# A change to a kernel

A Trainium2 kernel in raw Bass. Each change is traced through the code before it is run; then its result is given, and at the end why.

## The inputs

From the reference program:

~~~python
D_MODEL = 1024
BATCH = 1
SEQ = 512
DEPTH = 2
CHUNK = 64
N_EVEN = (DEPTH + 1) // 2
N_ODD = DEPTH // 2
RMS_EPS = 1e-6
ROPE_THETA = 10000.0
DN_HEADS = 4
DN_DK = 128
DN_DV = 128
DN_CONV = 4
DN_QK = DN_HEADS * DN_DK
DN_V = DN_HEADS * DN_DV
DIFF_HEADS = 4
DIFF_HD = 64
DIFF_QK = DIFF_HEADS * 2 * DIFF_HD
DIFF_V = DIFF_HEADS * 2 * DIFF_HD
Q_BLOCK = 128
IN0_SPLITS = (3 * DN_QK if DN_QK == DN_V else 2 * DN_QK + DN_V, DN_HEADS, DN_HEADS, DN_V, DIFF_QK, DIFF_QK, DIFF_V)
IN0_WIDTH = sum(IN0_SPLITS)
MIX0_OUT = DN_V + DIFF_V
CA_HEADS = 16
CA_HD = D_MODEL // CA_HEADS
CA_LEFT_CHUNKS = 8
REL_CLIP = 256
D_FF = 2816
FFN_CONV = 3
kernel_name = "hybrid_deltanet_diffattn_chunkband_convffn"
_drawn_inputs = setup_inputs
def setup_inputs(seed: int = 0) -> dict:
    key = jax.random.key(seed)
    ks = iter(jax.random.split(key, 40))
    def nrm(shape, scale):
        return jax.random.normal(next(ks), shape, jnp.float32) * scale
    def gain(shape):
        return 1.0 + nrm(shape, 0.02)
    dt = jnp.exp(jax.random.uniform(next(ks), (N_EVEN, DN_HEADS), jnp.float32, math.log(1e-3), math.log(1e-1)))
    return {
        "x": nrm((BATCH, SEQ, D_MODEL), 1.0),
        "even_norm_mix": gain((N_EVEN, D_MODEL)),
        "even_w_in": nrm((N_EVEN, D_MODEL, IN0_WIDTH), D_MODEL ** -0.5),
        "even_dn_conv": nrm((N_EVEN, DN_CONV, 2 * DN_QK + DN_V), DN_CONV ** -0.5),
        "even_dn_A_log": jnp.log(jax.random.uniform(next(ks), (N_EVEN, DN_HEADS), jnp.float32, 1.0, 16.0)),
        "even_dn_dt_bias": dt + jnp.log(-jnp.expm1(-dt)),
        "even_dn_norm": gain((N_EVEN, DN_DV)),
        "even_diff_lambda": nrm((N_EVEN, 4, DIFF_HD), 0.1),
        "even_diff_subln": gain((N_EVEN, 2 * DIFF_HD)),
        "even_w_out": nrm((N_EVEN, MIX0_OUT, D_MODEL), MIX0_OUT ** -0.5),
        "odd_norm_mix": gain((N_ODD, D_MODEL)),
        "odd_w_qkv": nrm((N_ODD, D_MODEL, 3 * CA_HEADS * CA_HD), D_MODEL ** -0.5),
        "odd_rel_bias": nrm((N_ODD, CA_HEADS, 2 * REL_CLIP + 1), 0.2),
        "odd_w_out": nrm((N_ODD, CA_HEADS * CA_HD, D_MODEL), (CA_HEADS * CA_HD) ** -0.5),
        "ffn_norm": gain((DEPTH, D_MODEL)),
        "ffn_w_in": nrm((DEPTH, D_MODEL, 2 * D_FF), D_MODEL ** -0.5),
        "ffn_conv_w": nrm((DEPTH, FFN_CONV, D_FF), FFN_CONV ** -0.5),
        "ffn_conv_b": nrm((DEPTH, D_FF), 0.01),
        "ffn_w_out": nrm((DEPTH, D_FF, D_MODEL), D_FF ** -0.5),
        "final_norm": gain((D_MODEL,)),
    }
def setup_inputs(seed=0):
    import zlib
    import numpy as np
    out = dict(_drawn_inputs(seed))
    spreads = {}
    factors = {'even_dn_norm': 6.875,
     'even_diff_subln': 4.756,
     'odd_norm_mix': 8.0,
     'odd_rel_bias': 3.428,
     'ffn_norm': 3.089,
     'ffn_conv_b': 8.0,
     'final_norm': 2.828}
    for name, (base, spread) in spreads.items():
        noise = np.random.default_rng([zlib.crc32(name.encode()), seed]).standard_normal(out[name].shape)
        drawn = base * np.exp(spread * noise) if base else spread * noise
        out[name] = __import__('jax').numpy.asarray(drawn.astype(out[name].dtype))
    for name, factor in factors.items():
        out[name] = (out[name] * factor).astype(out[name].dtype)
    return out
~~~

## The kernel

This version passes the check below. Parts that the changes do not touch are left out, as marked.

~~~python
import math
from contextlib import ExitStack
import numpy as np
import concourse.bass as bass
from concourse import mybir
F32 = mybir.dt.float32
R32 = mybir.dt.float32r
ALU = mybir.AluOpType
ACT = mybir.ActivationFunctionType
P = 128
S = 512
NB = S // P
D = 1024
KD = D // P
# ... lines 15 to 25 left out
GLEN = 640
# ... lines 27 to 30 left out
C_Q, C_K, C_V, C_AB, C_GATE, C_FQ, C_FK, C_FV = 0, 512, 1024, 1536, 1544, 2056, 2568, 3080
PV_EVEN, PV_FFN, PV_ODD, PV_FIN, PV_DNC, PV_DNN, PV_SUB = 0, 8, 24, 32, 40, 88, 89
PV_CW = (P, 2 * P)
# ... lines 34 to 37 left out
C_WIDTH = 8 * P + 3 * S
def constants():
# ... lines 40 to 53 left out
    cos, sin = np.cos(ang).T, np.sin(ang).T
# ... lines 55 to 62 left out
DN_JOBS = [[(f"{n}{h}", h + 2 * b) for n, b in _DN if p or n not in ("oc", "ro") for h in (0, 1)] for p in (0, 1)]
DN_POST = [("oc0", 2), ("oc1", 3), ("ro0", 2), ("ro1", 3)]
ROPE_JOBS = [("rot_q", 0), ("rot_k", 1)]
DIFF_JOBS = [(f"s{j}", j % 2) for j in range(8)] + [("ro", 2), ("vt", 3)] + [(f"t{b}", 2) for b in range(4)] \
    + [("oc", 2), ("pv", 3)] + ROPE_JOBS
DIFF_POST = [("ro", 2)]
# ... lines 69 to 74 stand in the diff
    def __init__(self):
        self.base, self.at = {}, [0] * 4
    def phase(self, name, jobs, times):
        self.base[name] = (list(self.at), jobs)
        for _, b in jobs:
            self.at[b] += times
    def use(self, phase, job, i):
        base, jobs = self.base[phase]
        b = dict(jobs)[job]
# ... lines 84 to 90 stand in the diff
    BANK.phase(f"dn{_p}", DN_JOBS[_p], 1)
BANK.phase("dn2", DN_POST, 1)
BANK.phase("rope", ROPE_JOBS, 1)
for _i in range(NH):
    BANK.phase(f"diff{_i}", [j for j in DIFF_JOBS if (_i or j[0] != "ro") and (_i < NH - 1 or j not in ROPE_JOBS)], 1)
BANK.phase(f"diff{NH}", DIFF_POST, 1)
BANK.phase("norm1", NORM_JOBS, 1)
BANK.phase("norm2", NORM_JOBS, 1)
BANK.phase("odd", ODD_JOBS, NPAIR)
BANK.phase("norm3", NORM_JOBS, 1)
BANK.phase("norm4", NORM_JOBS[:1], 1)
BANK.phase("yt", XT_JOBS, 1)
TURN = {ic: n for n, ic in enumerate([(i, c) for p in (0, 1) for i, c in
# ... lines 104 to 110 left out
UNIT = {}
# ... lines 112 to 116 left out
def build(nc, T, out):
    ctx = ExitStack()
    with ctx:
        def sb(name, shape, dt=F32, where=ctx):
            return where.enter_context(nc.sbuf_tensor(name, shape, dt))
        sems = {}
        def sem(name):
            if name not in sems:
                sems[name] = ctx.enter_context(nc.semaphore(name))
            return sems[name]
        place = ExitStack()
        xs = sb("x_start", [P, KD, S], F32, place)
# ... lines 129 to 136 left out
        mh = sb("mh", [P, KD, S], R32)
        ml = sb("ml", [P, KD, S], R32)
        raw = [sb(f"raw{s}", [P, 2048]) for s in (0, 1)]
        wh = [sb(f"wh{s}", [P, 2048], R32) for s in (0, 1)]
        wl = [sb(f"wl{s}", [P, 2048], R32) for s in (0, 1)]
        cst = sb("cst", [P, C_WIDTH])
        pv = sb("pv", [P, 3 * P])
# ... lines 144 to 175 left out
        ident, ones, triu = cblk(C_ID), cblk(C_ONE), cblk(C_TRIU)
# ... lines 177 to 183 left out
        xin = sb("xin", [P, NB, D], F32, start)
        prow = sb("prow", [P, 3, P], F32, start)
# ... lines 186 to 199 left out
        gh, gc, eg, be, nr, vn, st = [], [], [], [], [], [], []
# ... lines 201 to 216 left out
        oh = sb("oh", [P, KD, S], R32, mixer)
        ol = sb("ol", [P, KD, S], R32, mixer)
# ... lines 219 to 263 left out
        acc = [ctx.enter_context(nc.psum_tensor(f"acc{n}", [P, S], F32)) for n in range(4)]
        R = [ctx.enter_context(nc.psum_tensor(f"R{n}", [P, S], F32)) for n in range(4)]
        block = ctx.enter_context(nc.Block())
        def full(eng, phase, job, i):
            b, n = BANK.use(phase, job, i)
            eng.wait_ge(sem(f"R{b}_full"), n + 1)
            return R[b]
        def free(ins, phase, job, i):
            b, _ = BANK.use(phase, job, i)
            ins.then_inc(sem(f"R{b}_read"), 1)
        def read(eng, phase, job, i):
            b, n = BANK.use(phase, job, i)
            eng.wait_ge(sem(f"R{b}_read"), n + 1)
        def settled(eng, *waits):
            values = [v if isinstance(v, int) else eng.to_reg(v) for _, v in waits]
            eng.wait_ge(sem("cst_in"), 16)
# ... lines 280 to 289 left out
        ONE = KD * P
        def units_split_act(act, s, g, n=2 * ONE):
            act.wait_ge(sem(f"raw_full{s}"), 32 * (g + 1))
            if not (isinstance(g, int) and g == 0):
                act.wait_ge(sem(f"tile_full{s}"), 2 * g)
            nc.scalar.activation(wh[s][:, 0:n], raw[s][:, 0:n], ACT.Copy).then_inc(sem(f"w_head{s}"), 1)
        def units_split_dve(dve, s, g, n=2 * ONE):
            dve.wait_ge(sem(f"w_head{s}"), g + 1)
            nc.vector.tensor_tensor(wl[s][:, 0:n], raw[s][:, 0:n], wh[s][:, 0:n].bitcast(F32),
                                    ALU.subtract).then_inc(sem(f"w_tail{s}"), 1)
        def half_split_act(act, s, g):
            act.wait_ge(sem(f"raw_full{s}"), 32 * (g + 1))
            act.wait_ge(sem(f"tile_full{s}"), 2 * g)
            nc.scalar.activation(wh[s][:, 0:ONE], raw[s][:, 0:ONE], ACT.Copy).then_inc(sem(f"half_head{s}"), 1)
            nc.scalar.activation(wh[s][:, ONE:], raw[s][:, ONE:], ACT.Copy).then_inc(sem(f"w_head{s}"), 1)
        def half_split_dve(dve, s, g, half_, n):
            if half_ == 0:
                dve.wait_ge(sem(f"half_head{s}"), n + 1)
            else:
                dve.wait_ge(sem(f"w_head{s}"), g + 1)
            w = slice(half_ * ONE, (half_ + 1) * ONE)
            nc.vector.tensor_tensor(wl[s][:, w], raw[s][:, w], wh[s][:, w].bitcast(F32), ALU.subtract)\
                .then_inc(sem(f"w_tail{s}" if half_ else f"half_tail{s}"), 1)
        def rest_split_act(act):
            nc.scalar.activation(wh[1][:, ONE:], raw[1][:, ONE:], ACT.Copy).then_inc(sem("rest_head"), 1)
        def rest_split_dve(dve, n):
            dve.wait_ge(sem("rest_head"), n + 1)
            nc.vector.tensor_tensor(wl[1][:, ONE:], raw[1][:, ONE:], wh[1][:, ONE:].bitcast(F32),
                                    ALU.subtract).then_inc(sem("rest_tail"), 1)
        @block.sync
        def _(sp):
            def load(s, g, pieces):
                if not (isinstance(g, int) and g == 0):
                    sp.wait_ge(sem(f"w_tail{s}"), g)
                for dst, src in pieces:
                    sp.dma_start(dst, src).then_inc(sem(f"raw_full{s}"), 16)
            def pair(s, w, c0, c1):
                v = raw[s][:, :].rearrange("p (t k n) -> p t k n", t=2, k=KD)
                wv = w.rearrange("(k p) n -> p k n", p=P)
                return [(v[:, 0, :, :], wv[:, :, bass.ds(c0, P)]), (v[:, 1, :, :], wv[:, :, bass.ds(c1, P)])]
            def one(s, w, c0):
                v = raw[s][:, 0:KD * P].rearrange("p (k n) -> p k n", k=KD)
                wv = w.rearrange("(k p) n -> p k n", p=P)
                return [(v[:, 0:4, :], wv[:, 0:4, bass.ds(c0, P)]), (v[:, 4:8, :], wv[:, 4:8, bass.ds(c0, P)])]
            def down(s, w, j0, count, c0):
                v = raw[s][:, 0:count * P].rearrange("p (k n) -> p k n", k=count)
# ... lines 336 to 342 stand in the diff
            w0 = T["even_w_in"][0]
            for p in (0, 1):
                for h in (0, 1):
# ... lines 346 to 358 stand in the diff
                load(1, i + UNIT["diff"], one(1, w0, i * P + C_FV))
            def out_proj(w, base, n):
                for i in (0, 1):
                    for s in (0, 1):
                        if (i, s) == (1, 1):
                            sp.wait_ge(sem("rest_tail"), n + 1)
                        load(s, i + base, pair(s, w, i * 512 + 256 * s, i * 512 + 256 * s + P))
            def mlp_loads(layer):
                wi, wo = T["ffn_w_in"][layer], T["ffn_w_out"][layer]
                for n, (j0, count) in enumerate(HALVES):
                    with sp.Fori(0, count // 2) as i:
                        for s in (0, 1):
                            c = i * 256 + (j0 + s) * P
                            load(s, i + UNIT[f"in{layer}{n}"], pair(s, wi, c, c + FF))
# ... lines 373 to 384 left out
            for k in range(KD):
                read(sp, "yt", f"x{k}", 0)
                sp.dma_start(ov[:, :, k, :], ob[k % 2][:, :, :]).then_inc(sem(f"out_done{k % 2}"), 16)
            for s in (0, 1):
                sp.wait_ge(sem(f"out_done{s}"), 16 * KD // 2)
        @block.gpsimd
        def _(pool):
            def pdma(dst, src):
                pool.dma_start(dst, src).then_inc(sem("p_in"), 16)
# ... lines 394 to 414 left out
            pool.wait_ge(sem("m_tail"), KD)
            pool.dma_start(rb, T["odd_rel_bias"][0]).then_inc(sem("rb_in"), 16)
# ... lines 417 to 428 left out
                    pool.tensor_tensor(blk(e["A"]), blk(e["N"]), rows(cblk(C_M16)), ALU.mult).then_inc(sem(f"A_E{h}"), 1)
# ... lines 430 to 460 left out
            def load_bias(m, head):
                row = gscr[bass.ds(head, 1), :, :]
                for p0, p1, n in ((0, 64, 448), (64, P, S)):
                    src = bass.AP(tensor=row.tensor, offset=row.offset + (127 + p0 * (GLEN - 1)),
                                  ap=[[GLEN - 1, p1 - p0], [1, n]])
                    pool.dma_start(gb[m][p0:p1, 0:n], src).then_inc(sem(f"gb_full{m}"), 16)
# ... lines 467 to 478 left out
        def _(pe):
            def job(phase, name, i, first=True):
                b, n = BANK.use(phase, name, i)
                if not (isinstance(n, int) and n == 0):
                    pe.wait_ge(sem(f"R{b}_read"), n)
                return R[b]
            def done(ins, phase, name, i):
                b, _ = BANK.use(phase, name, i)
                ins.then_inc(sem(f"R{b}_full"), 1)
            HEADS = (True, True)
            def features(s, g, mov, tiles=2, kn=KD, norm=None, ready=None, halves=None):
                last_form = (True, False) if norm is not None or ready is not None else (False, True)
                forms = (HEADS, (not last_form[0], not last_form[1]), last_form)
                ws = [w[s][:, 0:tiles * kn * P].rearrange("p (t k n) -> p t k n", t=tiles, k=kn) for w in (wh, wl)]
                if not (isinstance(g, int) and g == 0):
                    pe.wait_ge(sem(f"acc_free{s}"), 2 * g)
                for t in range(tiles):
                    for k0 in range(0, kn, 4):
                        ks = range(k0, min(k0 + 4, kn))
                        done_ = 0
                        for form in forms:
                            if t == 0 and k0 == 0 and form == HEADS:
                                if halves is None:
                                    pe.wait_ge(sem(f"w_head{s}"), g + 1)
                                else:
                                    pe.wait_ge(sem(f"half_head{s}"), halves + 1)
                            if t == 0 and k0 == 0 and not form[0]:
                                if halves is None:
                                    pe.wait_ge(sem(f"w_tail{s}"), g + 1)
                                else:
                                    pe.wait_ge(sem(f"half_tail{s}"), halves + 1)
                            if t == 1 and k0 == 0 and halves is not None and form == HEADS:
# ... lines 511 to 518 stand in the diff
                                if norm is not None and s == 0 and t == 0 and not form[1]:
                                    pe.wait_ge(sem("m_tail"), KD * norm + k + 1)
                                if ready is not None and t == 0 and form == HEADS:
                                    ready("head", k)
                                if ready is not None and t == 0 and not form[1]:
                                    ready("tail", k)
                                last = nc.tensor.matmul(acc[2 * s + t][:, :], ws[0 if form[0] else 1][:, t, k, :],
                                                        mov[0 if form[1] else 1][:, k, :],
                                                        start=form == HEADS and k == 0,
                                                        stop=form == last_form and k == kn - 1)
                                done_ += 1
                                if done_ == 3 * len(ks) and k == kn - 1:
                                    last.then_inc(sem(f"tile_full{s}"), 3 - tiles)
                                if done_ % 3 == 0:
                                    yield
            def both(a, b):
                yield from a
                yield from b
            def run(gen, n=1000):
                for _ in range(n):
                    if next(gen, 0) == 0:
                        return
# ... lines 541 to 544 left out
                return last
            def norm_sums(n):
                pe.wait_ge(sem("ssum"), 9 * n + 9)
                r = job(f"norm{n}", "col", 0)
                done(token_sums(r, 0, ssum), f"norm{n}", "col", 0)
            def norm_rows(n):
# ... lines 551 to 571 stand in the diff
                r = job("ab", "ab", 0)
                for b in range(NB):
                    t = slice(b * P, (b + 1) * P)
                    for k in range(KD):
                        nc.tensor.matmul(r[:, b * 16:b * 16 + 16], mh[:, k, t], abx[:, k, :],
                                         start=(k == 0), stop=False)
                        last = nc.tensor.matmul(r[:, b * 16:b * 16 + 8], ml[:, k, t], abx[:, k, 0:8],
                                                start=False, stop=(k == KD - 1))
                done(last, "ab", "ab", 0)
            def dn_units(g):
                return both(features(0, g, (mh, ml)), features(1, g, (mh, ml)))
            def attn_units(g):
                return both(features(0, g, (mh, ml)), features(1, g, (mh, ml), tiles=1))
# ... lines 585 to 604 left out
            def dn_pair(p, fill):
                ph = f"dn{p}"
                def each(name, h, a, b, tr=False):
# ... lines 608 to 614 left out
                    done(last, ph, f"{name}{h}", 0)
                def step(groups, name, a, b, reads=(), need=()):
                    for h in (0, 1):
                        for s_, v_ in need:
                            pe.wait_ge(sem(f"{s_}{h}"), v_)
                        for n in reads:
                            read(pe, ph, f"{n}{h}", 0)
                        e = d[h]
                        each(name, h, e[a], triu if b == "triu" else e[b] if b else None, tr=b is None)
                    give(fill, groups)
                for h in (0, 1):
                    pe.wait_ge(sem(f"sqk{h}"), p + 1)
                    r = job(ph, f"sq_c{h}", 0)
                    token_sums(r, 0, d[h]["sqq"])
# ... lines 629 to 634 stand in the diff
                    r = job(ph, f"gcol{h}", 0)
                    nc.tensor.matmul(r[:, 0:NB], triu, gh[h][:, :], start=True, stop=True)
                    done(nc.tensor.matmul(r[:, NB:2 * NB], ones, gh[h][:, :], start=True, stop=True), ph, f"gcol{h}", 0)
                give(fill, 4)
                spread(p, "rk", "sqk", "dk", p)
                if p:
# ... lines 641 to 709 left out
            def scores(ph, i, b, n):
# ... lines 711 to 715 left out
                for step, (x_, y) in enumerate(((0, 0), (0, 1), (1, 0))):
                    for m in (0, 1):
                        ins = nc.tensor.matmul(r[m][:, w], qs[x_][half[m], b * P:(b + 1) * P], ks[y][half[m], w],
# ... lines 719 to 813 left out
            def out_terms(base, parts, ready, rest):
                forms = (HEADS, (False, True), (True, False))
                for n, heads in enumerate(parts):
                    for s, t in ((0, 0), (0, 1), (1, 0), (1, 1)):
                        ws = [w[s][:, :].rearrange("p (t k n) -> p t k n", t=2, k=KD) for w in (wh, wl)]
                        done_ = 0
                        for form in forms:
                            if n == 0 and t == 0 and form == HEADS:
                                pe.wait_ge(sem(f"w_head{s}"), base + 1)
                                pe.wait_ge(sem(f"acc_free{s}"), 2 * base)
                            if n == 0 and t == 0 and not form[0]:
                                pe.wait_ge(sem(f"w_tail{s}"), base + 1)
# ... lines 826 to 829 left out
                            for k in heads:
# ... lines 831 to 834 left out
                                ins = nc.tensor.matmul(acc[2 * s + t][:, :], ws[0 if form[0] else 1][:, t, k, :],
                                                       (oh if form[1] else ol)[:, k, :], start=form == HEADS and k == 0,
                                                       stop=form == (True, False) and k == KD - 1)
                                if form == (True, False) and k == KD - 1:
                                    ins.then_inc(sem(f"tile_full{s}"), 1)
# ... lines 840 to 842 left out
            def mlp_layer(layer, norm):
                for n, (j0, count) in enumerate(HALVES):
                    g0 = UNIT[f"in{layer}{n}"]
                    if n == 0:
                        first = features(0, g0, (mh, ml), norm=norm)
                        run(first, KD)
                        norm_sums(norm)
                        run(first, 4)
                        norm_rows(norm)
                        run(first)
                        run(features(1, g0, (mh, ml)))
                    with pe.Fori(1 if n == 0 else 0, count // 2) as i:
                        for s in (0, 1):
                            run(features(s, i + g0, (mh, ml)))
                    g0 = UNIT[f"ff{layer}{n}"]
                    before = 12 * n + JF * layer
                    def products(g, src=None):
                        for s in (0, 1):
                            run(features(s, g, (ah, al), tiles=1, kn=count, ready=src))
# ... lines 862 to 871 stand in the diff
            def chained(*gens):
                for g in gens:
                    yield from g
            def heads_wait(part, k):
                pe.wait_ge(sem(f"oc_{part}" if k < NH else f"o_{part}"), k % NH + 1)
            out0 = UNIT["out0"]
            fill = chained(dn_units(1), dn_units(2), dn_units(3), *(attn_units(UNIT["diff"] + i) for i in range(NH)),
                           out_terms(out0, (range(6), (6,)), heads_wait, 1))
# ... lines 880 to 886 left out
                if i < NH - 1:
                    upto(fill, 120 + 24 * (i + 1) + AHEAD)
                else:
                    give(fill, 4)
                diff_sums(i)
            give(fill, 100)
# ... lines 893 to 899 stand in the diff
            norm_sums(2)
            run(first, 4)
            norm_rows(2)
            run(first)
            with pe.Fori(0, NPAIR - 1) as i:
                odd_pair(i, attn_units(i + (UNIT["odd"] + 1)))
            def pairs_wait(part, k):
                if part == "head":
                    pe.wait_ge(sem("o_head"), NH + k + 1)
                else:
                    read(pe, "odd", "pv", k)
            out1 = UNIT["out1"]
# ... lines 912 to 918 stand in the diff
                r = job("yt", f"x{k}", 0)
                pe.wait_ge(sem("x_gain"), k + 1)
                for b in range(NB):
                    last = nc.tensor.transpose(r[:, b * P:(b + 1) * P], x[:, k, b * P:(b + 1) * P], ident)
                done(last, "yt", f"x{k}", 0)
        @block.scalar
        def _(act):
            A = nc.scalar.activation
            def x_tile(norm, k, s):
                g = pv[:, bass.ds(k + PV_NORM[norm], 1)]
                if norm < 4:
                    A(dyn(mh, k), dyn(x, k), ACT.Copy, scale=g).then_inc(sem("m_head"), 1)
                settled(act, ("ssum", k + max(9 * norm, 1)))
                A(sq[s][:, :], dyn(x, k), ACT.Square).then_inc(sem("sq_full"), 1)
                if norm == 4:
                    settled(act, ("sq_full", k + (KD * norm + 1)))
                    A(dyn(x, k), dyn(x, k), ACT.Copy, scale=g).then_inc(sem("x_gain"), 1)
            def norm_roots(n):
                if n:
                    act.wait_ge(sem("rstd"), n)
                r = full(act, f"norm{n}", "col", 0)
                free(A(sdc[:, :], r[:, 0:NB], ACT.Sqrt, bias=epsc[:, :], scale=1.0 / D), f"norm{n}", "col", 0)
            def adma(dst, src):
                act.dma_start(dst, src).then_inc(sem("pa_in"), 16)
            def rows_in(src, r0):
                adma(prow[r0:r0 + src.shape[0], 0, :], src)
            v = "(k p) -> k p"
            rows_in(T["even_norm_mix"][0].rearrange(v, p=P), PV_EVEN)
            for l in (0, 1):
                rows_in(T["ffn_norm"][l].rearrange(v, p=P), PV_FFN + 8 * l)
            rows_in(T["odd_norm_mix"][0].rearrange(v, p=P), PV_ODD)
            rows_in(T["final_norm"].rearrange(v, p=P), PV_FIN)
            rows_in(T["even_dn_conv"][0].rearrange("t (k p) -> (t k) p", p=P), PV_DNC)
            rows_in(T["even_dn_norm"], PV_DNN)
# ... lines 953 to 969 stand in the diff
            def silu(i, c, dst):
                n = TURN[i, c]
                act.wait_ge(sem("conv"), 4 * n + 4)
                A(dst, cta[n % 2][:, :], ACT.Silu).then_inc(sem("silu"), 1)
            def qk_evac(p):
                for h in (0, 1):
# ... lines 976 to 979 left out
                    if p:
                        full(act, f"dn{p - 1}", f"rq{h}", 0)
                    for n, src in (("sqq", "qT"), ("sqk", "kT")):
                        A(e[n], e[src], ACT.Square).then_inc(sem(f"{n}{h}"), 1)
# ... lines 984 to 992 left out
            def stack(ph, i):
                for n, (name, src) in enumerate((("q", aq), ("k", ak)) if ph == "diff" else (("q", o_aq), ("k", o_ak))):
# ... lines 995 to 998 left out
                    A((qs, ks)[n][0], src[:, :], ACT.Copy).then_inc(sem(name + "_head"), 1)
# ... lines 1000 to 1006 left out
            def dn_pair(p, evac):
# ... lines 1008 to 1020 left out
                for h in (0, 1):
                    e = d[h]
                    act.wait_ge(sem(f"dm{h}"), p + 1)
                    A(e["decN"], e["decN"], ACT.Exp, scale=-1.0).then_inc(sem(f"eN{h}"), 1)
# ... lines 1025 to 1047 left out
            first = qk_evac(0)
# ... lines 1049 to 1051 left out
            A(abt[1][:, :, :], abt[1][:, :, :], ACT.Exp, scale=-1.0).then_inc(sem("ab_e"), 1)
            A(abt[2][:, :, :], abz[:, :, 4:8], ACT.Exp, scale=-1.0).then_inc(sem("ab_e"), 1)
# ... lines 1054 to 1065 left out
            def diff_head(i):
# ... lines 1067 to 1090 left out
                for k in ((), (0, 1), (2, 3), ())[i]:
                    act.wait_ge(sem("om"), k + 1)
                    A(oh[:, k, :], om[:, k, :], ACT.Copy).then_inc(sem("oc_head"), 1)
# ... lines 1094 to 1107 left out
                A(nq[:, 0, :], nq[:, 0, :], ACT.Sqrt, scale=1.0 / P).then_inc(sem("root_od"), 1)
            def diff_round(i):
                read(act, f"diff{i + 1}", "ro", 0)
                A(oh[:, NH + i, :], osb[:, :], ACT.Copy).then_inc(sem("o_head"), 1)
            def odd_pair(i, evac):
# ... lines 1113 to 1142 left out
                A(dyn(oh, i), R[3][:, :], ACT.Copy).then_inc(sem("o_head"), 1)
# ... lines 1144 to 1157 left out
            def mlp(layer, norm_after, last):
                for n, (j0, count) in enumerate(HALVES):
                    g0 = UNIT[f"in{layer}{n}"]
                    base = 11 * layer + 6 * n
                    with act.Fori(0, count // 2) as i:
                        for s in (0, 1):
                            j = 2 * i + (j0 + s)
                            settled(act, (f"acc_free{s}", 2 * i + (2 * g0 + 1)))
                            A(cta[s][:, :], cb[s][:, ALPHA - 2:ALPHA - 2 + S], ACT.Identity,
                              bias=pv[:, bass.ds(j + (PV_CB + JF * layer), 1)],
                              scale=pv[:, bass.ds(j + PV_CW[layer], 1)]).then_inc(sem("mtap"), 1)
                            act.wait_ge(sem(f"mconv{s}"), 2 * i + (2 * base + 2))
                            A(sl[s][:, :], cta[s][:, :], ACT.Silu).then_inc(sem("msilu"), 1)
                            settled(act, ("prod", 2 * i + (2 * base + s + 1)))
                            A(dyn(ah, 2 * i + s), pd[s][:, :], ACT.Copy).then_inc(sem("a_head"), 1)
# ... lines 1173 to 1200 left out
        def _(dve):
            V = nc.vector
            step = sem("dve_step")
            def norm_rstd(n):
                if n:
                    read(dve, f"norm{n}", "col", 0)
# ... lines 1207 to 1212 left out
                V.tensor_tensor(blk(sq[0][:, :]), rows(ident), cols(rcol[:, :]), ALU.mult).then_inc(sem("diag"), 1)
                r = full(dve, f"norm{n}", "row", 0)
                free(V.tensor_copy(rstd[:, :], r[:, :]), f"norm{n}", "row", 0)
                read(dve, f"norm{n}", "row", 0)
            def x_tail(norm, k):
                dve.wait_ge(sem("m_head"), k + (KD * norm + 1))
# ... lines 1219 to 1245 stand in the diff
                g = 4 * p + (1, 2, 3)[c]
                buf, to = cb[n % 2], cta[n % 2]
                if part == 0:
                    dve.wait_ge(sem(f"tile_full{h}"), g)
                    if n:
                        dve.wait_ge(sem("conv"), 4 * n)
                    V.tensor_tensor(buf[:, ALPHA:ALPHA + S], acc[2 * h + c % 2][:, :], rstd[:, :], ALU.mult)\
                        .then_inc(sem(f"acc_free{h}"), 1)
                    dve.wait_ge(sem(f"acc_free{h}"), g)
                for tap in (0, 1) if part == 0 else (2, 3):
                    at = PV_DNC + 12 * tap + 4 * c + i
                    o = ALPHA - 3 + tap
                    if tap == 0:
                        if n >= 2:
                            dve.wait_ge(sem("silu"), n - 1)
                        ins = V.tensor_scalar(to[:, :], buf[:, o:o + S], pv[:, at:at + 1], None, ALU.mult)
                    else:
                        dve.wait_ge(sem("conv"), 4 * n + tap)
                        ins = V.scalar_tensor_tensor(out=to[:, :], in0=buf[:, o:o + S], scalar=pv[:, at:at + 1],
                                                     in1=to[:, :], op0=ALU.mult, op1=ALU.add)
                    ins.then_inc(sem("conv"), 1)
            def half_splits(s, g):
                dve.wait_ge(sem(f"w_head{s}"), g + 1)
                for n in (0, 1):
                    w = slice(n * ONE, (n + 1) * ONE)
                    ins = V.tensor_tensor(wl[s][:, w], raw[s][:, w], wh[s][:, w].bitcast(F32), ALU.subtract)
                    if n:
                        ins.then_inc(sem(f"w_tail{s}"), 1)
# ... lines 1274 to 1291 left out
            def both_tails(ph, i):
                for name, src, (head, tail) in (("q", aq if ph == "diff" else o_aq, qs),
                                                ("k", ak if ph == "diff" else o_ak, ks)):
                    dve.wait_ge(sem(name + "_head"), (i if ph == "diff" else i + NH) + 1)
                    V.tensor_tensor(tail, src[:, :], head.bitcast(F32), ALU.subtract).then_inc(sem(name + "_tail"), 1)
# ... lines 1297 to 1300 left out
            def value_evac(dst, g, last):
# ... lines 1302 to 1304 left out
                V.tensor_tensor(dst[:, :], acc[2][:, :], rstd[:, :], ALU.mult).then_inc(sem("acc_free1"), 2)
            def odd_evac(i, g):
# ... lines 1307 to 1312 left out
                yield V.tensor_tensor(o_ak[:, :], acc[1][:, :], rstd[:, :], ALU.mult).then_inc(sem("acc_free0"), 1)
# ... lines 1314 to 1317 left out
            def rope(i):
                ph = f"diff{i - 1}" if i else "rope"
                for n, (name, dst) in enumerate((("rot_q", aq), ("rot_k", ak))):
# ... lines 1321 to 1324 left out
                    V.tensor_tensor(dst[:, :], dst[:, :], qc[n][:, :], ALU.add).then_inc(sem("roped"), 1)
            def own(ins, name, n):
                ins.then_inc(sem(name), 1)
# ... lines 1328 to 1344 left out
            def dn_pair(p, evac, pieces):
# ... lines 1346 to 1414 left out
                for h in (0, 1):
                    e = d[h]
                    read(dve, ph, f"At{h}", 0)
                    V.tensor_tensor(blk(e["U"]), rows(ident), blk(e["At"]), ALU.subtract).then_inc(sem(f"U0{h}"), 1)
# ... lines 1419 to 1455 left out
                for b in range(NB - 1):
                    for h in (0, 1):
                        r = full(dve, ph, f"kv{b}{h}", 0)
                        if b == 0:
                            ins = V.tensor_copy(st[h][:, :], r[:, 0:P])
                        else:
                            read(dve, ph, f"kv{b - 1}{h}", 0)
                            ins = V.scalar_tensor_tensor(out=st[h][:, :], in0=st[h][:, :],
# ... lines 1464 to 1481 left out
            first = qk_evac(0)
# ... lines 1483 to 1487 left out
            def chain(ins):
                n_step[0] += 1
                ins.then_inc(step, 1)
# ... lines 1491 to 1494 left out
            ins = V.tensor_tensor(abz[:, :, :], abz[:, :, :], parts[:, :, 1, :], ALU.add)
# ... lines 1496 to 1535 left out
            def diff_head(i):
# ... lines 1537 to 1597 left out
                V.tensor_tensor(blk(osd[:, :]), rows(ident), cols(nq[:, 1, :]), ALU.mult).then_inc(sem("do_diff"), 1)
# ... lines 1599 to 1606 left out
            def odd_pair(i, evac):
# ... lines 1608 to 1634 left out
                full(dve, "odd", "pv", i)
                dve.wait_ge(sem("o_head"), i + (NH + 1))
                free(V.tensor_tensor(dyn(ol, i), R[3][:, :], dyn(oh, i).bitcast(F32), ALU.subtract), "odd", "pv", i)
                next(evac, 0)
            def out_proj(base, norm):
                for i in (0, 1):
                    for s in (0, 1):
                        for t in (0, 1):
                            k = 4 * i + (2 * s + t)
                            dve.wait_ge(sem(f"tile_full{s}"), 2 * i + (2 * base + t + 1))
                            if norm == 1:
                                dve.wait_ge(sem("x_back"), 16 * KD // 2)
# ... lines 1647 to 1654 stand in the diff
                            x_tail(norm, 4 * i + (2 * s + t))
            def mlp(layer, norm_after, last):
                for n, (j0, count) in enumerate(HALVES):
                    g0 = UNIT[f"in{layer}{n}"]
                    base = 11 * layer + 6 * n
                    with dve.Fori(0, count // 2) as i:
                        for s in (0, 1):
                            j = 2 * i + (j0 + s)
                            w0 = PV_CW[layer]
                            dve.wait_ge(sem(f"tile_full{s}"), 2 * i + (2 * g0 + 1))
                            V.tensor_tensor(cb[s][:, ALPHA:ALPHA + S], acc[2 * s][:, :], rstd[:, :], ALU.mult)\
                                .then_inc(sem(f"acc_free{s}"), 1)
                            dve.wait_ge(sem("mtap"), 2 * i + (2 * base + s + 1))
                            for tap in (1, 2):
                                if tap == 2:
                                    dve.wait_ge(sem(f"mconv{s}"), 2 * i + (2 * base + 1))
# ... lines 1671 to 1678 left out
                            dve.wait_ge(sem("msilu"), 2 * i + (2 * base + s + 1))
                            dve.wait_ge(sem(f"acc_free{s}"), 2 * i + (2 * g0 + 2))
                            V.tensor_tensor(pd[s][:, :], ur[s][:, :], sl[s][:, :], ALU.mult).then_inc(sem("prod"), 1)
                            dve.wait_ge(sem("a_head"), 2 * i + (2 * base + s + 1))
                            V.tensor_tensor(dyn(al, 2 * i + s), pd[s][:, :], dyn(ah, 2 * i + s).bitcast(F32),
                                            ALU.subtract).then_inc(sem("a_tail"), 1)
# ... lines 1685 to 1742 left out
~~~

## The check

Each version is built for the chip and then run in the instruction-level simulator with its race detector on. The run must end, and the outputs must be finite and agree with the reference within bounds. A version can fail by a data race, a semaphore race, a deadlock, NaN or inf, wrong values, a read of memory that it has not written, or a refusal by the build. The simulator fills memory that was never written with NaN and refuses most reads of bytes that still belong to an earlier tile. The race detector takes semaphore waits and drains, with what follows from them, as order. Queue order serves between TensorE's matmuls and transposes, except in the row-tile case below; on another engine it does not order a compute instruction's write after an earlier compute instruction's read, whatever the distance. It also counts as data races, when nothing orders them, two engines on one PSUM bank and 32-partition quadrant, reads included; two matmuls from different row tiles of one tiling mode into one bank and quadrant; and two Pool instructions in which different Q7 cores both read or both write the same 16 partitions, the cores being counted from each operand's start partition. A wait on an engine's compute instruction covers its earlier compute instructions. Most reads of SBUF or PSUM bytes last written under another tensor's name are refused, padding included.

## Change 1, to the kernel above

~~~diff
--- before.py
+++ after.py
@@ -69,6 +69,7 @@
 ODD_JOBS = [(f"s{j}", j % 2) for j in range(8)] + [("vt", 2), ("t0", 2), ("t1", 2), ("t20", 2), ("t21", 3), ("t30", 2),
                                                   ("t31", 3), ("pv", 3)]
 XT_JOBS = [(f"x{k}", k % 4) for k in range(KD)]
+XIN_JOBS = [("pv", 3)] + [(f"x{k}", k % 4) for k in range(4, KD)]
 NORM_JOBS = [("col", 1), ("row", 0)]
 AB_JOBS = [("ab", 3)]
 class Bank:
@@ -84,7 +85,7 @@
         mine = [n for n, bank in jobs if bank == b]
         return b, base[b] + len(mine) * i + mine.index(job)
 BANK = Bank()
-BANK.phase("xt", XT_JOBS, 1)
+BANK.phase("xt", XIN_JOBS, 1)
 BANK.phase("ab", AB_JOBS, 1)
 BANK.phase("norm0", NORM_JOBS[1:], 1)
 for _p in (0, 1):
@@ -336,7 +337,7 @@
                 wv = w[j0 * P:(j0 + count) * P, :].rearrange("(k p) n -> p k n", p=P)
                 h = count // 2
                 return [(v[:, 0:h, :], wv[:, 0:h, bass.ds(c0, P)]), (v[:, h:count, :], wv[:, h:count, bass.ds(c0, P)])]
-            sp.dma_start(cst[:, 0:P], T["consts"][:, 0:P]).then_inc(sem("cst_in"), 16)
+            sp.dma_start(cst[:, 0:2 * P], T["consts"][:, 0:2 * P]).then_inc(sem("cst_in"), 16)
             xv = T["x"][0].rearrange("(b p) d -> p b d", p=P)
             for b in range(NB):
                 sp.dma_start(xin[:, b, :], xv[:, b, :]).then_inc(sem(f"x_in{b}"), 16)
@@ -346,13 +347,12 @@
                     c = (2 * p + h) * P
                     load(h, 2 * p, pair(h, w0, c + C_Q, c + C_K))
                 if p == 0:
-                    sp.dma_start(cst[:, P:], T["consts"][:, P:]).then_inc(sem("cst_rest"), 16)
+                    sp.dma_start(cst[:, 2 * P:], T["consts"][:, 2 * P:]).then_inc(sem("cst_rest"), 16)
                 for h in (0, 1):
                     c = (2 * p + h) * P
                     load(h, 2 * p + 1, pair(h, w0, c + C_V, c + C_GATE))
                 if p == 0:
-                    for k in range(4):
-                        read(sp, "xt", f"x{k + 4}", 0)
+                    sp.wait_ge(sem("x_copied"), KD)
                     sp.dma_start(xscr, xs[:, :, :]).then_inc(sem("x_kept"), 16)
             with sp.Fori(0, NH) as i:
                 load(0, i + UNIT["diff"], pair(0, w0, i * P + C_FQ, i * P + C_FK))
@@ -511,8 +511,8 @@
                                 pe.wait_ge(sem(f"w_head{s}"), g + 1)
                             if t == 1 and k0 == 0 and halves is not None and not form[0]:
                                 pe.wait_ge(sem(f"w_tail{s}"), g + 1)
-                            if norm == 0 and t == 0 and k0 == 0 and form == HEADS:
-                                pe.wait_ge(sem("pv_copied"), 2)
+                            if isinstance(g, int) and g == 0 and k0 == 0 and form == HEADS:
+                                pe.wait_ge(sem("x_copied"), 2 * s + t + 1)
                             for k in ks:
                                 if norm is not None and s == 0 and t == 0 and form == HEADS:
                                     pe.wait_ge(sem("m_head"), KD * norm + k + 1)
@@ -551,21 +551,28 @@
                 pe.wait_ge(sem("diag"), n + 1)
                 r = job(f"norm{n}", "row", 0)
                 done(nc.tensor.matmul(r[:, :], ones, sq[0][:, :], start=True, stop=True), f"norm{n}", "row", 0)
+            def x_bank(k):
+                return acc[k] if k < 4 else job("xt", f"x{k}", 0)
+            def x_transposes(k, b):
+                last = nc.tensor.transpose(x_bank(k)[:, b * P:(b + 1) * P], xin[:, b, k * P:(k + 1) * P], ident)
+                if b == NB - 1 and k < 4:
+                    last.then_inc(sem("xa_full"), 1)
+                if b == NB - 1 and k >= 4:
+                    done(last, "xt", f"x{k}", 0)
             pe.wait_ge(sem("cst_in"), 16)
             for b in range(NB):
                 pe.wait_ge(sem(f"x_in{b}"), 16)
-            for k in range(KD):
-                r = job("xt", f"x{k}", 0)
-                for b in range(NB):
-                    last = nc.tensor.transpose(r[:, b * P:(b + 1) * P], xin[:, b, k * P:(k + 1) * P], ident)
-                done(last, "xt", f"x{k}", 0)
-                if k == 3:
+                for k in range(KD - 1):
+                    x_transposes(k, b)
+                if b == 1:
                     pe.wait_ge(sem("pa_in"), 16 * 8)
-                    nc.tensor.transpose(acc[0][:, 0:90], prow[0:90, 0, :], cst[0:90, 0:90]).then_inc(sem("pv_full"), 1)
-            pe.wait_ge(sem("p_in"), 16 * 6)
-            for t, n in ((1, 110), (2, 66)):
-                last = nc.tensor.transpose(acc[1][:, t * P:t * P + n], prow[0:n, t, :], cst[0:n, 0:n])
-            last.then_inc(sem("pv_full"), 1)
+                    pe.wait_ge(sem("p_in"), 16 * 6)
+                    r = job("xt", "pv", 0)
+                    for t, n in enumerate((90, 110, 66)):
+                        last = nc.tensor.transpose(r[:, t * P:t * P + n], prow[0:n, t, :], cst[0:n, 0:n])
+                    done(last, "xt", "pv", 0)
+            for b in range(NB):
+                x_transposes(KD - 1, b)
             def ab_tokens():
                 pe.wait_ge(sem("ab_split"), 1)
                 pe.wait_ge(sem("m_tail"), KD)
@@ -629,6 +636,8 @@
                     done(token_sums(r, NB, d[h]["sqk"]), ph, f"sq_c{h}", 0)
                 if p:
                     post_sums(p - 1)
+                if p == 0:
+                    pe.wait_ge(sem("cst_rest"), 16)
                 for h in (0, 1):
                     pe.wait_ge(sem(f"gbc{h}"), p + 1)
                     each("grow", h, d[h]["gbc"], triu)
@@ -862,10 +871,10 @@
                     products(g0, lambda part, k: pe.wait_ge(sem(f"a_{part}"), before + k + 1))
                     with pe.Fori(1, 4) as i:
                         products(i + g0)
-            first = both(features(0, 0, (mh, ml), norm=0), features(1, 0, (mh, ml)))
-            run(first, KD)
-            pe.wait_ge(sem("cst_rest"), 16)
+            first = both(features(0, 0, (mh, ml), norm=0, halves=0), features(1, 0, (mh, ml)))
+            run(first, KD + 4)
             norm_rows(0)
+            run(first, 4)
             run(first, KD)
             ab_tokens()
             run(first)
@@ -893,7 +902,7 @@
             diff_rows(NH - 1)
             run(out_terms(out0, ((), (7,)), heads_wait, 1))
             for s in (0, 1):
-                run(features(s, out0 + 1, (oh, ol), halves=0))
+                run(features(s, out0 + 1, (oh, ol), halves=1 - s))
             mlp_layer(0, 1)
             first = both(features(0, UNIT["odd"], (mh, ml), norm=2), features(1, UNIT["odd"], (mh, ml), tiles=1))
             run(first, KD)
@@ -912,7 +921,7 @@
             odd_pair(NPAIR - 1, out_terms(out1, (range(KD - 1),), pairs_wait, 2))
             run(out_terms(out1, ((), (KD - 1,)), pairs_wait, 2))
             for s in (0, 1):
-                run(features(s, out1 + 1, (oh, ol), halves=1))
+                run(features(s, out1 + 1, (oh, ol), halves=2 - s))
             mlp_layer(1, 3)
             norm_sums(4)
             for k in range(KD):
@@ -953,17 +962,31 @@
             rows_in(T["even_diff_subln"], PV_SUB)
             act.dma_start(abw[:, :, :], T["even_w_in"][0].rearrange("(k p) n -> p k n", p=P)[:, :, C_AB:C_AB + 8])\
                 .then_inc(sem("abw_in"), 16)
-            for b in range(NB):
+            def row_squares(b):
                 act.wait_ge(sem(f"x_in{b}"), 16)
                 A(xsq[:, b, :], xin[:, b, :], ACT.Square, accum_out=ss0[:, b:b + 1]).then_inc(sem("sq_full"), 2)
+            def first_head(k):
+                if k < 4:
+                    act.wait_ge(sem("xa_full"), k + 1)
+                    r = acc[k]
+                else:
+                    r = full(act, "xt", f"x{k}", 0)
+                A(mh[:, k, :], r[:, :], ACT.Copy, scale=pv[:, k:k + 1]).then_inc(sem("m_head"), 1)
+            for b in range(NB - 1):
+                row_squares(b)
+            read(act, "xt", "pv", 0)
+            for k in range(4):
+                first_head(k)
+            act.wait_ge(sem("raw_full0"), 16)
+            nc.scalar.activation(wh[0][:, 0:ONE], raw[0][:, 0:ONE], ACT.Copy).then_inc(sem("half_head0"), 1)
+            row_squares(NB - 1)
+            for k in range(4, KD):
+                first_head(k)
+            act.wait_ge(sem("raw_full0"), 32)
+            nc.scalar.activation(wh[0][:, ONE:], raw[0][:, ONE:], ACT.Copy).then_inc(sem("w_head0"), 1)
             act.wait_ge(sem("zeros"), 3)
             act.wait_ge(sem("sq_full"), 2 * NB)
             A(sdc[:, :], ss0[:, :], ACT.Sqrt, bias=epsc[:, :], scale=1.0 / D).then_inc(sem("root0"), 1)
-            units_split_act(act, 0, 0)
-            act.wait_ge(sem("pv_copied"), 1)
-            for k in range(KD):
-                read(act, "xt", f"x{k}", 0)
-                A(mh[:, k, :], xs[:, k, :], ACT.Copy, scale=pv[:, k:k + 1]).then_inc(sem("m_head"), 1)
             units_split_act(act, 1, 0)
             act.wait_ge(sem("abw_in"), 16)
             A(abx[:, :, 0:8], abw[:, :, :], ACT.Copy).then_inc(sem("ab_head"), 1)
@@ -1219,27 +1242,39 @@
                 V.scalar_tensor_tensor(out=dyn(ml, k), in0=dyn(x if norm else xs, k), scalar=pv[:, bass.ds(k + PV_NORM[norm], 1)],
                                        in1=dyn(mh, k).bitcast(F32), op0=ALU.mult, op1=ALU.subtract)\
                     .then_inc(sem("m_tail"), 1)
-            for k in range(KD):
-                r = full(dve, "xt", f"x{k}", 0)
-                free(V.tensor_copy(xs[:, k, :], r[:, :]), "xt", f"x{k}", 0)
-                if k == 3:
-                    dve.wait_ge(sem("pv_full"), 1)
-                    V.tensor_copy(pv[:, 0:90], acc[0][:, 0:90]).then_inc(sem("pv_copied"), 1)
-            units_split_dve(dve, 0, 0)
-            dve.wait_ge(sem("pv_copied"), 1)
-            x_tail(0, 0)
-            dve.wait_ge(sem("pv_full"), 2)
-            for t, n in ((1, 110), (2, 66)):
-                ins = V.tensor_copy(pv[:, t * P:t * P + n], acc[1][:, t * P:t * P + n])
-            ins.then_inc(sem("pv_copied"), 1)
-            for k in range(1, KD):
-                x_tail(0, k)
+            def first_tail(k):
+                dve.wait_ge(sem("m_head"), k + 1)
+                r = acc[k] if k < 4 else full(dve, "xt", f"x{k}", 0)
+                V.scalar_tensor_tensor(out=ml[:, k, :], in0=r[:, :], scalar=pv[:, k:k + 1], in1=mh[:, k, :].bitcast(F32),
+                                       op0=ALU.mult, op1=ALU.subtract).then_inc(sem("m_tail"), 1)
+            def keep(k):
+                b = BANK.use("xt", f"x{k}", 0)[0] if k >= 4 else 0
+                ins = V.tensor_copy(xs[:, k, :], (acc[k] if k < 4 else R[b])[:, :])
+                ins.then_inc(sem("x_copied"), 1)
+            r = full(dve, "xt", "pv", 0)
+            for t, n in enumerate((90, 110, 66)):
+                ins = V.tensor_copy(pv[:, t * P:t * P + n], r[:, t * P:t * P + n])
+            free(ins, "xt", "pv", 0)
+            read(dve, "xt", "pv", 0)
+            first_tail(0)
+            keep(0)
+            first_tail(1)
+            first_tail(2)
+            half_split_dve(dve, 0, 0, 0, 0)
+            first_tail(3)
+            keep(1)
+            for k in range(4, KD):
+                first_tail(k)
+            half_split_dve(dve, 0, 0, 1, 0)
+            keep(2)
+            keep(3)
+            for k in range(4, KD):
+                keep(k)
             norm_rstd(0)
             units_split_dve(dve, 1, 0)
             dve.wait_ge(sem("ab_head"), 1)
             V.tensor_tensor(abx[:, :, 8:16], abw[:, :, :], abx[:, :, 0:8].bitcast(F32), ALU.subtract)\
                 .then_inc(sem("ab_split"), 1)
-            dve.wait_ge(sem("pv_copied"), 2)
             V.tensor_scalar(sub8[:, :], pv[:, PV_SUB:PV_SUB + 1], 1.0 - LAM_INIT, None, ALU.mult).then_inc(step, 1)
             def conv(i, c, part):
                 n, p, h = TURN[i, c], i // 2, i % 2
@@ -1647,8 +1682,8 @@
                             V.tensor_tensor(dyn(x, k), dyn(x, k), acc[2 * s + t][:, :], ALU.add)\
                                 .then_inc(sem(f"acc_free{s}"), 1)
                         if i == 0:
-                            half_split_dve(dve, s, base + 1, 0, norm // 2)
-                            half_split_dve(dve, s, base + 1, 1, norm // 2)
+                            half_split_dve(dve, s, base + 1, 0, norm // 2 + 1 - s)
+                            half_split_dve(dve, s, base + 1, 1, norm // 2 + 1 - s)
                         else:
                             units_split_dve(dve, s, i + (base + 1))
                         for t in (0, 1):
~~~

### Trace

1. Hunks in order.
- XIN_JOBS is new: pv on bank 3, then x4..x7 on banks 0..3. Phase "xt" uses it.
- The cst load splits at 2P. The x store on sync waits `x_copied` >= 8.
- In `features`, the `pv_copied` wait becomes `x_copied` >= 2s+t+1 for g = 0.
- PE transposes go to acc[0..3] for k<4 (`xa_full`) and to R0..R3 for k>=4. pv goes to R3. The `cst_rest` wait moves into `dn_pair`.
- First features use `halves=0`. Later `halves` become 1-s and 2-s, with matching indices in the vector `out_proj`.
- ACT: row squares, `first_head`, and two half casts of raw[0] behind `raw_full0` 16 and 32.
- DVE: pv copies, `first_tail`, `keep`, half splits. The old `free(V.tensor_copy(xs...))` loop is gone.

2. Bank arithmetic. `phase` records `list(self.at)` and adds 1 per job. After "xt", at = [1,1,1,2], where the old code gave [2,2,2,2]. Inside "xt": pv is (3,0), x4 (0,0), x5 (1,0), x6 (2,0), x7 (3,1). "ab" is then (3,2), and norm0 "row" is (0,1).

3. PE start. Do the row-by-row transposes block? For b=0..3, k=0..6, `job` has n=0 for x4..x6, so there is no wait. After b=1, PE waits `pa_in` 128; eight `rows_in` calls give 128. The pv job also has n=0. x7 comes after the loop and waits R3_read >= 1. DVE supplies it with `free(ins, "xt", "pv", 0)`, after `full` on pv. The x7 transposes therefore start after the pv copies have read R3. No block here.

4. Is pv defined before use? DVE copies 90, 110 and 66 columns, then waits R3_read >= 1 itself. ACT also does `read(act, "xt", "pv", 0)` before using pv as scale. Both reads are covered. The transposes use ident from cst[:,0:P] under `cst_in`.

5. acc bank sharing. ACT reads acc[k] after `xa_full` >= k+1. DVE `first_tail(k)` waits `m_head` >= k+1, so ACT has finished with that bank. Features then write acc[2s+t] after `x_copied` >= 2s+t+1. The keeps run in order 0,1,2,3, each after its own `first_tail`, and a wait on an engine's compute instruction covers its earlier compute instructions. No collision in acc.

6. R0..R3 reads. DVE waits R{b}_full and `m_head` before `first_tail(k)`; `keep(k)` follows on the same engine. ACT is done with the bank by then. PSUM operands are legal on both engines, one tensor per instruction from PSUM.

7. Half casts. `act.wait_ge(sem("raw_full0"), 16)` guards raw[0][:, 0:ONE], while `load` issues two DMAs that each add 16 to that semaphore. The Trainium skill's DMA page says completion is not FIFO and that two DMAs in flight on one semaphore can mix their increments. So 16 need not mean that the first piece landed. This is a real ordering weakness. Whether this run reports it depends on how the two copies' increments are modelled, which the printed lines do not settle.

8. `half_head0` now counts 1 for the first unit, then one per out projection. So s=0 needs n = 1 and 2, and s=1 needs 0 and 1. `halves=1-s`, `2-s` and `norm // 2 + 1 - s` give exactly these.

9. PE progress to norm_rows(0). `run(first, KD + 4)` takes 8 yields for tile 0 and 4 for tile 1's first four k. Tile 1's tail forms need `w_tail0` >= 1, from `half_split_dve(dve, 0, 0, 1, 0)`, which needs `w_head0` from ACT after `first_head(7)`. Those depend only on x7, so PE gets through.

10. Now the banks' release. Question: who increments R{b}_read for x4..x7? The removed block did, with `free(..., "xt", f"x{k}", 0)`. In its place, `keep` has only `ins.then_inc(sem("x_copied"), 1)`. It computes `b` but uses it only to choose R[b]. `first_tail` increments `m_tail`; `first_head` increments `m_head` and calls `full`, never `free`. The single "xt" release printed in the new code is pv's, on bank 3.

11. Follow to the consumer. `norm_rows(0)` waits `diag` >= 1, then calls `job("norm0", "row", 0)` with (0,1): `pe.wait_ge(sem("R0_read"), 1)`. R0_read is 0, since x4 was R0's only job and nothing released it. PE stops.

12. Can anything else raise R0_read? The next release on bank 0 is DVE's `free(V.tensor_copy(rstd...), "norm0", "row", 0)` in `norm_rstd(0)`, behind `full`, R0_full >= 2. R0_full is 1 from x4; the second increment is the row matmul on the blocked PE. PE waits for DVE and DVE for PE. Left-out lines are unchanged, and in the passing kernel bank 0's count of 2 came from the two removed frees, so no spare increment is indicated.

13. Had that wait passed, "ab" needs R3_read >= 2 with only pv's 1, the same gap on bank 3. The x store itself uses `x_copied` >= 8, which DVE does reach, so it does not block.

14. Remaining place: `cst_rest` moves to `dn_pair(0)` before `grow` and `gcol`, which use triu. The ones block at P:2P is now in the first load, so `norm_rows` has its operand under `cst_in`; that needs C_ONE = 1, and that line is left out.

15. Weighing. The missing release of x4..x7 stops PE and DVE on every schedule at the first norm's row broadcast. The shared `raw_full0` wait comes earlier but is only a possible report, so it ranks second as a semaphore race. The forecast is a deadlock.

Verdict before the run: it deadlocks (chance of passing: 3 in 100).

### Result

The version failed with a semaphore race.

~~~text
SemaphoreRace: Activation (I-5257) waits for semaphore $105 raw_full0 >= 16, which can be met by SP (I-57) (incremented it to 16) and also by SP (I-58) (incremented it to 32): on hardware the wait may pass after either.
~~~

## Trying a fix

Step 7 found this race: Activation's raw_full0 >= 16 can be met by either SP copy, I-57 or I-58. The cast must count both, 32. Steps 10 to 13 found the unreleased x4 to x7; `keep` must free those banks, and the x store must wait for that.

~~~diff
--- before.py
+++ after.py
@@ -353,5 +353,6 @@
                     load(h, 2 * p + 1, pair(h, w0, c + C_V, c + C_GATE))
                 if p == 0:
-                    sp.wait_ge(sem("x_copied"), KD)
+                    for k in range(4, KD):
+                        read(sp, "xt", f"x{k}", 0)
                     sp.dma_start(xscr, xs[:, :, :]).then_inc(sem("x_kept"), 16)
             with sp.Fori(0, NH) as i:
@@ -978,5 +979,5 @@
             for k in range(4):
                 first_head(k)
-            act.wait_ge(sem("raw_full0"), 16)
+            act.wait_ge(sem("raw_full0"), 32)
             nc.scalar.activation(wh[0][:, 0:ONE], raw[0][:, 0:ONE], ACT.Copy).then_inc(sem("half_head0"), 1)
             row_squares(NB - 1)
@@ -1249,7 +1250,9 @@
                                        op0=ALU.mult, op1=ALU.subtract).then_inc(sem("m_tail"), 1)
             def keep(k):
-                b = BANK.use("xt", f"x{k}", 0)[0] if k >= 4 else 0
-                ins = V.tensor_copy(xs[:, k, :], (acc[k] if k < 4 else R[b])[:, :])
-                ins.then_inc(sem("x_copied"), 1)
+                if k < 4:
+                    V.tensor_copy(xs[:, k, :], acc[k][:, :]).then_inc(sem("x_copied"), 1)
+                else:
+                    b, _ = BANK.use("xt", f"x{k}", 0)
+                    free(V.tensor_copy(xs[:, k, :], R[b][:, :]), "xt", f"x{k}", 0)
             r = full(dve, "xt", "pv", 0)
             for t, n in enumerate((90, 110, 66)):
~~~

Both raw copies now count before either half is cast, and the next load waits w_tail0, so no later increment can meet the wait. The frees bring the R reads to 1, 1, 1 and 2, matching the phase bases; x_copied stops at 4, the highest count PE needs. The later keeps cover the earlier ones for the store. The left-out constant offsets and the reuse of xin's bytes remain the risk, but a pass is likelier. Chance of passing: 77 in 100.

The patched version passed the check.

The pass confirms that waiting for both copies ends the reported race. The patched version was not run on a chip. It adds more order than needed: the first half's cast reads one copy's bytes yet now waits for two, so its overlap with the second copy is given up, and the later wait for 32 is idle. The try's "must count both" is too strict: a semaphore of its own for the first copy would let the first cast wait for that copy alone. No run shows the deadlock that the frees in `keep` answer.

## Why change 1 failed

A wait for at least a count races with an increment that it did not count when that increment can stand in for one that it counted and is ordered neither after the wait nor after the increments that it counted. `load` issues the two copies of raw[0] with no wait between them, so neither order holds for the second copy. The Trainium skill's page "DMA: Bandwidth & Descriptors" says that when two DMAs in flight share a semaphore, the later one's early completions can fill the count before the earlier one has fully landed. Before the change, `units_split_act` waited for `32 * (g + 1)`.

A chip could be harmed: the second DMA's increments can make up the count while bytes of the first half are still missing, and the cast would read them.

The trace in hindsight. Step 7 had the fault in hand and left it open: "Whether this run reports it depends on how the two copies' increments are modelled, which the printed lines do not settle." The check lists a semaphore race as a failure, and two unordered increments of 16 against a wait for 16 are one. Step 15 then called it "only a possible report", although it conceded that this wait "comes earlier": it stands before the last row squares and `first_head(4)`, whereas the missing release bites only at `norm_rows(0)`. The forecast of a deadlock was therefore not what the run reported.

Steps 10 to 13 describe a second gap that holds on the printed lines. Step 9's "Those depend only on x7" is false: the cast that raises `w_head0` also waits for `raw_full0` >= 32, that is for both raw copies. Its conclusion that PE gets through stands, since neither copy waits for PE.

To carry over. When a change waits for part of a semaphore's total, list every increment in flight on it; if two DMAs with no wait between them both raise it, the partial value identifies neither. An increment beyond the count is harmless when it is ordered after the wait, or after the increments that the wait counted.
